# A change to a kernel

A Trainium2 kernel in raw Bass. Each change is traced through the code before it is run; then its result is given, and at the end why.

## The inputs

From the reference program:

~~~python
D_MODEL = 1024
BATCH = 1
SEQ = 2048
DEPTH = 1
CHUNK = 64
N_META = 16
HEAD_DIM = 64
A_HEADS = 8
A_KV_HEADS = 2
A_WINDOW = 128
A_WINDOW_CHUNKS = A_WINDOW // CHUNK
B_HEADS = 8
B_KV_RANK = 128
IDX_HEADS = 8
IDX_DIM = 64
TOPK_MAX = 256
B_Q_BLOCK = 64
D_FF = -(-8 * D_MODEL // (3 * 256)) * 256
DEEPNORM_ALPHA = (2 * DEPTH) ** 0.25
DEEPNORM_BETA = (8 * DEPTH) ** -0.25
A_Q = A_HEADS * HEAD_DIM
A_KV = A_KV_HEADS * HEAD_DIM
B_Q = B_HEADS * HEAD_DIM
IN_COLS = (A_Q, A_KV, A_KV, B_Q, B_KV_RANK, IDX_HEADS * IDX_DIM, IDX_DIM, IDX_HEADS, 2 * D_MODEL)
IN_WIDTH = sum(IN_COLS)
kernel_name = "hybrid_swa_sink_dsa_gated_deepnorm"
_drawn_inputs = setup_inputs
def setup_inputs(seed: int = 0) -> dict:
    key = jax.random.key(seed)
    ks = jax.random.split(key, 24)
    def nrm(k, shape, scale):
        return jax.random.normal(k, shape, jnp.float32) * scale
    beta = DEEPNORM_BETA
    return {
        "x": nrm(ks[0], (BATCH, SEQ, D_MODEL), 1.0),
        "meta_tokens": nrm(ks[1], (N_META, D_MODEL), 1.0),
        "ln0_g": 1.0 + nrm(ks[2], (D_MODEL,), 0.02),
        "ln0_b": nrm(ks[3], (D_MODEL,), 0.02),
        "w_in": nrm(ks[4], (DEPTH, D_MODEL, IN_WIDTH), D_MODEL ** -0.5),
        "b_gate": nrm(ks[5], (DEPTH, 2 * D_MODEL), 0.02),
        "kv_norm_g": 1.0 + nrm(ks[6], (DEPTH, B_KV_RANK), 0.02),
        "w_uk": nrm(ks[7], (DEPTH, B_HEADS, B_KV_RANK, HEAD_DIM), B_KV_RANK ** -0.5),
        "w_uv": nrm(ks[8], (DEPTH, B_HEADS, B_KV_RANK, HEAD_DIM), B_KV_RANK ** -0.5),
        "k_idx_g": 1.0 + nrm(ks[9], (DEPTH, IDX_DIM), 0.02),
        "k_idx_b": nrm(ks[10], (DEPTH, IDX_DIM), 0.02),
        "sinks": nrm(ks[11], (DEPTH, A_HEADS), 0.5),
        "w_o_a": nrm(ks[12], (DEPTH, A_Q, D_MODEL), A_Q ** -0.5 * beta),
        "w_o_b": nrm(ks[13], (DEPTH, B_Q, D_MODEL), B_Q ** -0.5 * beta),
        "w_out": nrm(ks[14], (DEPTH, D_MODEL, D_MODEL), D_MODEL ** -0.5 * beta),
        "ln1_g": 1.0 + nrm(ks[15], (DEPTH, D_MODEL), 0.02),
        "ln1_b": nrm(ks[16], (DEPTH, D_MODEL), 0.02),
        "w_ff_gate": nrm(ks[17], (DEPTH, D_MODEL, D_FF), D_MODEL ** -0.5),
        "w_ff_up": nrm(ks[18], (DEPTH, D_MODEL, D_FF), D_MODEL ** -0.5),
        "w_ff_down": nrm(ks[19], (DEPTH, D_FF, D_MODEL), D_FF ** -0.5 * beta),
        "ln2_g": 1.0 + nrm(ks[20], (DEPTH, D_MODEL), 0.02),
        "ln2_b": nrm(ks[21], (DEPTH, D_MODEL), 0.02),
    }
def setup_inputs(seed=0):
    import zlib
    import numpy as np
    out = dict(_drawn_inputs(seed))
    spreads = {}
    factors = {'meta_tokens': 8.0,
     'b_gate': 8.0,
     'kv_norm_g': 8.0,
     'k_idx_g': 5.134,
     'k_idx_b': 6.364,
     'sinks': 8.0,
     'ln1_g': 2.748,
     'ln1_b': 2.729,
     'ln2_g': 2.953,
     'ln2_b': 2.749}
    for name, (base, spread) in spreads.items():
        noise = np.random.default_rng([zlib.crc32(name.encode()), seed]).standard_normal(out[name].shape)
        drawn = base * np.exp(spread * noise) if base else spread * noise
        out[name] = __import__('jax').numpy.asarray(drawn.astype(out[name].dtype))
    for name, factor in factors.items():
        out[name] = (out[name] * factor).astype(out[name].dtype)
    return out
~~~

## The kernel

This version passes the check below. Parts that the changes do not touch are left out, as marked.

~~~python
from contextlib import ExitStack
import concourse.bass as bass
from concourse import mybir
ALU = mybir.AluOpType
ACT = mybir.ActivationFunctionType
AX = mybir.AxisListType.X
F32 = mybir.dt.float32
F32R = mybir.dt.float32r
I32 = mybir.dt.int32
BF16 = mybir.dt.bfloat16
P = 128
D = 1024
# ... lines 13 to 17 left out
HEADS = 8
DH = 64
# ... lines 20 to 22 left out
GROUP = 512
NG = SEQ // GROUP
TPG = GROUP // P
# ... lines 26 to 31 left out
SPLIT_CHUNKS = 16
GATE_COL = 1992
FIRST_CHUNKS, KEY_CHUNKS = [4, 5, 10, 15, 11, 12, 13, 14], 4
# ... lines 35 to 44 left out
IDX_AHEAD = 4 * HEADS
# ... lines 46 to 54 left out
def f32(ap):
    return ap.bitcast(F32)
class Scope(ExitStack):
# ... lines 58 to 64 left out
    def sem(self, name):
        self.all_sems.append(self.enter_context(self.nc.semaphore(f"{self.tag}_{name}")))
        return self.all_sems[-1]
    def sems(self, name, n=2):
        return [self.sem(f"{name}{i}") for i in range(n)]
# ... lines 70 to 73 left out
def make_identity(nc, pool, ident, ready):
    pool.memset(ident[:, :], 0.0)
    pool.drain()
    pool.affine_select(out=ident[:, :], in_=ident[:, :], compare_op=ALU.not_equal, fill=1.0, base=0,
# ... lines 78 to 80 left out
def blocks(t):
    many = -(-width(t) // 1024)
    size = -(-width(t) // many // META) * META
# ... lines 84 to 91 stand in the diff
    return units + [(c, g, left + many + k) for k, c in enumerate(OTHERS) for g in (0, 1)], LEFT + 2 * OTHERS, half
def piece_steps():
    def columns(n):
        m, (t, h), q = n + IDX_AHEAD, divmod(n, HEADS), (n + HEADS) // (2 * HEADS)
# ... lines 96 to 102 stand in the diff
        passed += columns(n) if n >= -IDX_AHEAD else 0
        due = KT * (n - FIRST_STEP + 1) if n < -IDX_AHEAD else lead + (many_in_all - lead) * passed / total + KT * (n > LAST_STEP - HEADS)
        m = n + IDX_AHEAD + 4
        if m >= 0 and m % HEADS == 0 and m < STEPS:
            due = max(due, KT * (m // HEADS + 4))
        many = max(0, min(int(due + 0.01), many_in_all) - done)
        if done < first_half:
            many = min(many, first_half - done)
            held_at = n if done + many == first_half else held_at
        elif n <= held_at + RELOAD_STEPS:
            many = 0
        steps[n] = range(done, done + min(many, KT))
        done = steps[n].stop
    assert done == many_in_all
    return steps
# ... lines 118 to 124 stand in the diff
def pieces_in(n):
    return [divmod(p, KT) for p in PIECE_STEPS.get(n, [])]
def units_in(n):
    return [u for u, c in pieces_in(n) if c == KT - 1]
def units_behind(n, lag):
    return units_in(n - lag) if n - lag < -IDX_AHEAD else units_in(n - lag - 1) if n - lag > -IDX_AHEAD else []
def project_and_select(nc, x, meta_tokens, ln0_g, ln0_b, w_in, b_gate, kv_norm_g, k_idx_g, k_idx_b, h0, proj, v_nat, h_kept, c_kept, dist_kept, late_score, w_uk, wuk_t):
    c_nat_kept, c_hi_kept, c_lo_kept = c_kept
    with Scope(nc, "pj") as s:
        h_hi, h_lo = [s.sb(f"h_hi{u}", [P, KT, GROUP], F32R) for u in range(2)], [s.sb(f"h_lo{u}", [P, KT, GROUP], F32R) for u in range(2)]
        ident = s.sb("ident", [P, P])
# ... lines 136 to 138 left out
        first_loaded = s.sems("first_loaded")
        of_units = (s.sems("w_loaded"), s.sem("hi_ready"), s.sem("lo_ready"), s.sem("acc_ready"), s.sem("acc_copied"), s.sems("stored", 3), s.sems("h_loaded"),
                    s.sem("g_loaded"), s.sem("key_loaded"), s.sem("nat_ready"), s.sem("square_ready"), s.sem("var_ready"), s.sem("rstd_ready"),
                    s.sem("norm_ready"), s.sem("back_ready"), s.sem("key_hi"), s.sem("key_lo"), s.sem("v_stored"), s.sems("n_stored"), s.sems("c_stored"))
        of_search = (s.sem("iota_ready"), s.sem("scale_ready"), s.sem("wi_loaded"), s.sem("wi_ready"), s.sem("widx_ready"), s.sem("qi_loaded"), s.sem("qi_hi"), s.sem("qi_lo"),
                     s.sem("idx_ready"), s.sem("rel_ready"), s.sem("rel_free"), s.sem("idx_done"), s.sems("count_ready"), s.sems("sign_ready"),
                     s.sems("cand_ready"), s.sems("kth_ready"), s.sem("fix_ready"), s.sem("fix_counted"), s.sem("dist_ready"), s.sem("dist_stored"))
# ... lines 146 to 148 left out
        with Scope(nc, "ln") as a:
            xt = [a.sb(f"x{u}", [P, D]) for u in range(2)]
            spare = [late_score[1][:, c // 2, c % 2 * D:c % 2 * D + D] for c in range(4)] + [late_score[0][:, c, 0:D] for c in range(2)]
            raws = [t[:, :, :] for t in raw] + [t.rearrange("p (k c) -> p k c", k=KT) for t in spare]
            hm_hi, hm_lo = a.sb("hm_hi", [P, KT, META], F32R), a.sb("hm_lo", [P, KT, META], F32R)
            held_hi = [a.sb(f"held_hi{c}", [P, KT, P], F32R) for c in range(len(FIRST_CHUNKS))]
            held_lo = [a.sb(f"held_lo{c}", [P, KT, P], F32R) for c in range(len(FIRST_CHUNKS))]
            hb = [a.sb(f"h{v}", [P, D]) for v in range(3)]
            gain, shift = a.sb("gain", [P, D]), a.sb("shift", [P, D])
            stats = [a.sb(f"stats{u}", [P, 2, 6]) for u in range(2)]
            mean_var = [a.sb(f"mv{u}", [P, 2]) for u in range(2)]
            var_eps = [a.sb(f"ve{u}", [P, 1]) for u in range(2)]
            rstd = [a.sb(f"rstd{u}", [P, 1]) for u in range(2)]
# ... lines 162 to 166 left out
            gain_loaded, shift_loaded = a.sem("gain_loaded"), a.sem("shift_loaded")
            zero_ready, zero_stored = a.sem("zero_ready"), a.sem("zero_stored")
            x_loaded, w_loaded = a.sems("x_loaded"), a.sems("w_loaded", len(FIRST_CHUNKS))
# ... lines 170 to 197 stand in the diff
                return 0 if g == NG else META + g * GROUP
            with nc.Block() as block:
                @block.sync
                def _(sp):
# ... lines 202 to 210 left out
                    def load_held(c):
                        sp.dma_start(raws[c], columns(FIRST_CHUNKS[c])).then_inc(w_loaded[c], 16)
                    def store_sum(k):
                        g, c = SUMS[k]
                        row, col = FIRST_CHUNKS[c] * P, PAD + first_column(g)
                        sp.wait_ge(acc_copied, k + 1)
                        sp.dma_start(proj[row:row + P, col:col + width_of(g)], part[k % 3][:, 0:width_of(g)]).then_inc(part_stored[k % 3], 16)
# ... lines 218 to 224 left out
                    sp.dma_start(shift[:, :], ln0_b.rearrange("(a d) -> a d", a=1).to_broadcast([P, D])).then_inc(shift_loaded, 16)
                    load_held(0)
                    sp.wait_ge(zero_ready, 1)
# ... lines 228 to 234 stand in the diff
                        if 0 < i < NF:
# ... lines 236 to 252 stand in the diff
                    for v in range(3):
                        sp.wait_ge(h_stored[v], 16 * len(range(v, NT, 3)))
                        sp.wait_ge(part_stored[v], 16 * len(range(v, len(SUMS), 3)))
                @block.gpsimd
                def _(pool):
                    make_identity(nc, pool, ident, id_ready)
# ... lines 259 to 261 left out
                    def inverse_root(i):
                        n, u = TOKENS[i][1], i % 2
                        pool.wait_ge(var_ready, i + 1)
                        pool.tensor_tensor(rstd[u][0:n, :], var_eps[u][0:n, :], half_ln[0:n, :], ALU.pow).then_inc(rstd_ready, 1)
# ... lines 266 to 270 left out
                    for i in range(NT):
                        inverse_root(i)
                        if i == 1:
# ... lines 274 to 282 stand in the diff
                @block.vector
                def _(dve):
                    def statistics(i):
                        n, u, v = TOKENS[i][1], i % 2, i % 3
                        dve.wait_ge(x_loaded[u], 16 * (i // 2 + 1))
                        for c in range(2):
                            dve.bn_stats(stats[u][0:n, c, :], xt[u][0:n, c * 512:c * 512 + 512])
# ... lines 290 to 294 left out
                        dve.tensor_scalar(var_eps[u][0:n, :], mean_var[u][0:n, 1:2], 1e-5, None, ALU.add).then_inc(var_ready, 1)
# ... lines 296 to 300 left out
                        dve.scalar_tensor_tensor(out=hb[v][0:n, :], in0=xt[u][0:n, :], scalar=mean_var[u][0:n, 0:1], in1=gain[0:n, :],
                                                 op0=ALU.subtract, op1=ALU.mult).then_inc(centered, 1)
                    def low_part(i):
# ... lines 304 to 312 stand in the diff
                @block.tensor
                def _(pe):
                    def turn(i):
# ... lines 316 to 319 left out
                        for c in range(KT):
                            last = pe.transpose(turned[i % 2][:, c, 0:n], hb[i % 3][0:n, c * P:c * P + P], ident[0:n, 0:n])
                        last.then_inc(turned_ready, 1)
# ... lines 323 to 329 stand in the diff
                        for e in range(KT):
                            last = matmul3(pe, acc[k % 4][:, 0:width_of(g)], held_hi[c][:, e, :], held_lo[c][:, e, :], hi[:, e, :], lo[:, e, :],
# ... lines 332 to 345 stand in the diff
                        act.wait_ge(w_loaded[c], 16)
                        act.activation(held_hi[c][:, :, :], raws[c], ACT.Copy).then_inc(held_hi_ready, 1)
                    def scale(i):
                        n, u = TOKENS[i][1], i % 2
                        act.wait_ge(centered, i + 1)
                        act.wait_ge(rstd_ready, i + 1)
                        act.activation(hb[i % 3][0:n, :], hb[i % 3][0:n, :], ACT.Copy, scale=rstd[u][0:n, :]).then_inc(scaled, 1)
                    def high_part(i):
                        n, g = TOKENS[i][1], i // TPG
                        act.wait_ge(turned_ready, i + 1)
                        if g in (2, 3):
                            act.wait_ge(acc_ready, NF * (g - 1))
                            act.wait_ge(kept_stored[g - 2], 32)
                        act.activation(split_of(h_hi, hm_hi, i), turned[i % 2][:, :, 0:n], ACT.Copy).then_inc(hi_ready, 1)
                    def copy_sum(k):
                        n = width_of(SUMS[k][0])
                        act.wait_ge(acc_ready, k + 1)
                        if k >= 3:
                            act.wait_ge(part_stored[k % 3], 16 * (k // 3))
                        else:
# ... lines 366 to 384 stand in the diff
            row = [a.sb(f"row{v}", [P, GROUP]) for v in range(3)]
            bias_rows = a.sb("bias_rows", [SPLIT_CHUNKS, P])
            ki_hi = a.sb("ki_hi", [P, L], F32R)
            kg, bias, stats, mean_var = a.sb("kg", [P, DH]), a.sb("bias", [P, SPLIT_CHUNKS]), a.sb("stats", [P, 6]), a.sb("mv", [P, 2])
            square, var_eps = a.sb("square", [P, 1]), a.sb("ve", [P, 2])
            ki_lo = a.sb("ki_lo", [P, L], F32R)
            kb, rstd, neg_scale, undo = a.sb("kb", [P, DH]), a.sb("rstd", [P, 2]), a.sb("neg_scale", [P, HEADS // 2]), a.sb("undo", [P, 2])
            count, wanted, sign = a.sb("count", [P, 2]), a.sb("wanted", [P, 2]), a.sb("sign", [P, 2])
            cg = a.sb("cg", [P, P])
            cin, kin, vin = a.sb("cin", [P, P]), a.sb("kin", [DH, P]), a.sb("vin", [P, P])
            cn, kn, vn = [a.sb(f"cn{u}", [P, P]) for u in range(2)], [a.sb(f"kn{u}", [P, 2, DH]) for u in range(2)], a.sb("vn", [P, P])
# ... lines 396 to 416 left out
            nat, back = a.ps("nat", [P, 512]), a.ps("back", [P, 512])
            big_i = [a.ps(f"big_i{u}", [P, 1024]) for u in range(2)]
            (w_loaded, hi_ready, lo_ready, acc_ready, acc_copied, stored, h_loaded, g_loaded, key_loaded, nat_ready, square_ready, var_ready,
             rstd_ready, norm_ready, back_ready, key_hi, key_lo, v_stored, n_stored, c_stored) = of_units
            (iota_ready, scale_ready, wi_loaded, wi_ready, widx_ready, qi_loaded, qi_hi, qi_lo, idx_ready, rel_ready, rel_free, idx_done, count_ready,
# ... lines 422 to 427 stand in the diff
                return [(a, min(size, width(t) - a)) for a in range(0, width(t), size)]
            idx_at = {item: i for i, item in enumerate((m, b) for m in range(STEPS) for b in range(len(cuts(m // HEADS))))}
# ... lines 430 to 452 left out
            with nc.Block() as block:
                @block.sync
                def _(sp):
                    sp.dma_start(wi_all[:, 0:EARLY], proj[R_WI:R_WI + HEADS, PAD + META:PAD + META + EARLY]).then_inc(wi_loaded, 16)
                    sp.dma_start(wuk.rearrange("r (h d) -> r h d", h=HEADS), w_uk[0].rearrange("h r d -> r h d")).then_inc(wi_loaded, 16)
                    sp.dma_start(bias_rows[:, :], b_gate[0].rearrange("(c p) -> c p", p=P)).then_inc(wi_loaded, 16)
                    sp.dma_start(cg[:, :], kv_norm_g.to_broadcast([P, P])).then_inc(g_loaded, 16)
                    sp.dma_start(kg[:, :], k_idx_g.to_broadcast([P, DH])).then_inc(g_loaded, 16)
                    sp.dma_start(kb[:, :], k_idx_b.to_broadcast([P, DH])).then_inc(g_loaded, 16)
                    def load_keys(j):
                        first, n = KEY_TILES[j]
                        if j:
                            sp.wait_ge(nat_ready, j)
# ... lines 466 to 474 left out
                    def load_qi(t):
# ... lines 476 to 478 left out
                        for half in range(2):
                            sp.dma_start(qi[half * DH:half * DH + DH, :, :],
# ... lines 481 to 489 stand in the diff
                        col = PAD + META + g * GROUP
                        sp.wait_ge(acc_copied, u + 1)
                        sp.dma_start(proj[chunk * P:chunk * P + P, col:col + GROUP], row[u % 3][:, :]).then_inc(stored[u % 3], 16)
                    def store_keys(j):
                        first, n = KEY_TILES[j]
# ... lines 495 to 497 left out
                    def store_natural(j):
                        first, n = KEY_TILES[j]
                        sp.wait_ge(square_ready, j + 1)
                        sp.dma_start(v_nat[first + PAD:first + PAD + n, :], vn[0:n, :]).then_inc(v_stored, 16)
                        sp.wait_ge(norm_ready, j + 1)
                        sp.dma_start(c_nat_kept[first:first + n, :], cn[j % 2][0:n, :]).then_inc(n_stored[j % 2], 16)
# ... lines 504 to 510 left out
                    for n in range(FIRST_STEP, LAST_STEP + 1):
                        m = n + IDX_AHEAD
                        for u in units_in(n):
# ... lines 514 to 516 left out
                            if u + 1 == 12:
                                for v in range(3):
                                    sp.wait_ge(stored[v], 16)
# ... lines 520 to 523 left out
                            if u == LATE_WI - 1:
# ... lines 525 to 527 left out
                            if 3 <= u < NK + 3:
                                store_keys(u - 3)
                            for r in range(2):
# ... lines 531 to 537 stand in the diff
                            for sem in done_with:
                                sp.sem_clear(sem)
                        if measured(n - 1) is not None:
                            store_distances(measured(n - 1))
                    store_row(len(UNITS) - 1)
                    for v in range(3):
                        sp.wait_ge(stored[v], 16 * len(range(v, len(UNITS), 3)))
# ... lines 545 to 550 left out
                def _(pool):
# ... lines 552 to 556 left out
                    def low_part(k, quarters=range(4)):
                        for e in quarters:
                            if e == 0:
                                pool.wait_ge(hi_ready, k + 1)
                            of = slice(2 * e, 2 * e + 2)
                            last = pool.tensor_tensor(w_lo[k % 2][:, of, :], raw[k % 2][:, of, :], f32(w_hi[k % 2][:, of, :]), ALU.subtract)
                            if e == 3:
                                last.then_inc(lo_ready, 1)
                    def low_parts(n, quarters):
                        for u in units_in(n):
                            k = UNITS[u][2]
                            if u == LAST_OF_LOAD[k] and k + 2 < len(LOADS):
                                low_part(k + 2, quarters)
                    def inverse_root(j):
                        rows = KEY_TILES[j][1]
                        pool.wait_ge(var_ready, j + 1)
                        pool.tensor_tensor(rstd[0:rows, :], var_eps[0:rows, :], half[0:rows, :], ALU.pow).then_inc(rstd_ready, 1)
                    def low_index(t):
                        pool.drain()
                        pool.wait_ge(qi_hi, t + 1)
                        pool.tensor_tensor(qi_2[t % 2][DH:P, :, :], qi[DH:P, :, :], f32(qi_2[t % 2][DH:P, :, :]), ALU.subtract).then_inc(qi_lo, 1)
# ... lines 578 to 669 left out
                            if r == ROUNDS - 1:
                                settle_first(q)
                    low_part(1)
# ... lines 673 to 681 stand in the diff
                        low_parts(n - 2, [1])
                        part_a(n, 1)
                        low_parts(n - 2, [2])
                        part_b(n, 1)
                        low_parts(n - 2, [3])
                        if m >= 0 and m % HEADS == 4 and m // HEADS + 1 < TILES:
                            low_index(m // HEADS + 1)
# ... lines 689 to 705 stand in the diff
                        if j:
                            pe.wait_ge(key_lo, j)
                        if j == LATE_WI - 2:
                            turn_late_wi()
                        pe.transpose(back[:, 0:n], cn[j % 2][0:n, :], ident[0:n, 0:n])
                        pe.transpose(back[:, P:P + n], kn[j % 2][0:n, :, :].rearrange("p a d -> p (a d)"), ident[0:n, 0:n]).then_inc(back_ready, 1)
# ... lines 712 to 727 left out
                    def index(m, b):
                        t, h = divmod(m, HEADS)
                        i = idx_at[m, b]
                        a0, wb = cuts(t)[b]
                        if h == 0 and b == 0:
                            pe.wait_ge(qi_lo, t + 1)
# ... lines 734 to 739 stand in the diff
                            pe.matmul(big_i[i % 2][:, a:a + n], qi_2[t % 2][:, h, :], ki_hi[:, cols], start=True, stop=False)
                            last = pe.matmul(big_i[i % 2][:, a:a + n], qi_2[t % 2][:, h, :], ki_lo[:, cols], start=False, stop=True)
                        last.then_inc(idx_ready, 1)
                    def turn_late_wi():
                        pe.wait_ge(wi_loaded, 64)
                        for t in range(EARLY // P, TILES):
                            at = 2 * P + (t - EARLY // P) * HEADS
                            pe.transpose(back[:, at:at + HEADS], wi_all[:, t * P:t * P + P], ident[0:HEADS, 0:HEADS])
                    def turn_constants():
# ... lines 749 to 753 left out
                        pe.transpose(back[:, P:P + SPLIT_CHUNKS], bias_rows[:, :], ident[0:SPLIT_CHUNKS, 0:SPLIT_CHUNKS]).then_inc(wi_ready, 1)
# ... lines 755 to 768 left out
                def _(act):
                    def high_part(k):
# ... lines 771 to 775 left out
                        act.activation(w_hi[k % 2][:, :, :], raw[k % 2][:, :, :], ACT.Copy).then_inc(hi_ready, 1)
                    def evacuate(u):
                        chunk, g, k = UNITS[u]
                        act.wait_ge(acc_ready, u + 1)
                        if u >= 3:
                            act.wait_ge(stored[u % 3], 16 * (u // 3))
                        if chunk < SPLIT_CHUNKS:
                            act.activation(row[u % 3][:, :], acc[u % 2][:, :], ACT.Copy).then_inc(acc_copied, 1)
# ... lines 784 to 786 left out
                    def squares(j):
                        n = KEY_TILES[j][1]
                        act.wait_ge(nat_ready, j + 1)
# ... lines 790 to 798 stand in the diff
                        if j >= 2:
                            act.wait_ge(c_stored[j % 2], 32 * (j // 2))
                        if j == LATE_WI - 2:
                            many = TILES - EARLY // P
                            act.activation(w_idx[:, EARLY // P:TILES, :], back[:, 2 * P:2 * P + many * HEADS].rearrange("p (t h) -> p t h", h=HEADS), ACT.Copy,
                                           scale=HEADS ** -0.5 * DH ** -0.5).then_inc(widx_ready, 1)
                        act.activation(ch[j % 2][:, 0:n], back[:, 0:n], ACT.Copy)
                        act.activation(ki_hi[:, first:first + n], back[:, P:P + n], ACT.Copy).then_inc(key_hi, 1)
                    def high_index(t):
                        act.wait_ge(qi_loaded, 32 * (t + 1))
                        act.activation(qi_2[t % 2][:, :, :], qi[:, :, :], ACT.Copy).then_inc(qi_hi, 1)
                    def rectify(m, b):
# ... lines 811 to 815 left out
                        act.activation(rel[i % RELS][:, 0:wb], big_i[i % 2][:, 0:wb], ACT.Relu).then_inc(rel_ready, 1)
                    def orient(q):
# ... lines 818 to 821 left out
                        act.activation(junk_s[:, 0:width(t)], score_of(t), ACT.Sign, accum_out=one(count, 1)).then_inc(count_ready[1], 1)
# ... lines 823 to 827 left out
                    def tally(q, r):
# ... lines 829 to 837 left out
                        act.activation(junk_s[:, 0:width(t)], score_of(t), ACT.Sign, bias=one(cand, 1), accum_out=one(count, 1)).then_inc(count_ready[1], 1)
# ... lines 839 to 848 left out
                    act.activation(w_idx[:, 0:EARLY // P, :], back[:, 0:EARLY // P * HEADS].rearrange("p (t h) -> p t h", h=HEADS), ACT.Copy,
                                   scale=HEADS ** -0.5 * DH ** -0.5)
# ... lines 851 to 877 left out
                            high_index(m // HEADS + 1)
                    for u in units_in(LAST_STEP):
                        evacuate(u)
# ... lines 881 to 889 stand in the diff
                        dve.tensor_scalar(var_eps[0:n, 1:2], mean_var[0:n, 1:2], 1e-5, None, ALU.add)
                        dve.tensor_scalar(var_eps[0:n, 0:1], square[0:n, :], 1.0 / P, 1e-6, ALU.mult, ALU.add)
                        dve.drain()
                        dve.sem_inc(var_ready, 1)
                        dve.wait_ge(rstd_ready, j + 1)
                        if j >= 2:
# ... lines 896 to 903 stand in the diff
                        dve.tensor_tensor(kn[j % 2][0:n, 0, :], kn[j % 2][0:n, 1, :], kb[0:n, :], ALU.add)
                        dve.drain()
                        dve.tensor_copy(kn[j % 2][0:n, 1, :], kn[j % 2][0:n, 0, :]).then_inc(norm_ready, 1)
                    def low_keys(j):
                        first, n = KEY_TILES[j]
# ... lines 909 to 927 left out
                    def orient(q):
                        if handed(q):
                            dve.wait_ge(kth_ready[0], handed(q))
                        dve.tensor_scalar(junk_v[:, 0:width(2 * q)], score_of(2 * q), 0.0, None, ALU.is_ge, ALU.add, accum_out=one(count, 0)).then_inc(count_ready[0], 1)
# ... lines 932 to 965 left out
                    def tally(q, r):
# ... lines 967 to 976 left out
                    def tally_fix(q):
                        t = 2 * q + 1
                        dve.wait_ge(fix_ready, q)
                        dve.tensor_scalar(greater[:, 0:width(t)], score_of(t), fix_cand[:, :], None, ALU.is_ge, ALU.add,
                                          accum_out=fix_count[:, :]).then_inc(fix_counted, 1)
# ... lines 982 to 1110 left out
def attention(nc, proj, v_nat, wuk_t, w_uv, sinks, attn, c_kept, dist_kept, score, done_with):
    c_nat_kept, c_hi_kept, c_lo_kept = c_kept
    with Scope(nc, "at") as s:
        ident = s.sb("ident", [P, P])
# ... lines 1115 to 1152 left out
        id_ready, const_ready, w_loaded, c_loaded = s.sem("id_ready"), s.sem("const_ready"), s.sem("w_loaded"), s.sems("c_loaded")
        iota_ready, iota_used = s.sem("iota_ready"), s.sem("iota_used")
        qa_loaded, qb_loaded, v_loaded, dist_loaded = s.sem("qa_loaded"), s.sem("qb_loaded"), s.sem("v_loaded"), s.sems("dist_loaded")
        q_scaled = s.sem("q_scaled")
        count_ready, sign_ready, cand_ready, kth_ready = s.sems("count_ready"), s.sems("sign_ready"), s.sems("cand_ready"), s.sems("kth_ready")
        fix_ready, fix_counted = s.sem("fix_ready"), s.sem("fix_counted")
        log_ready, log_free, u_ready, p_ready = s.sem("log_ready"), s.sem("log_free"), s.sem("u_ready"), s.sem("p_ready")
        turn_ready, turn_free, pt_free = s.sems("turn_ready"), s.sems("turn_free"), s.sems("pt_free", PT)
# ... lines 1161 to 1219 left out
        with nc.Block() as block:
            @block.sync
            def _(sp):
# ... lines 1223 to 1226 left out
                for half in range(2):
                    sp.dma_start(k_win[half * DH:half * DH + DH, :, 0:META],
                                 proj[R_KA:R_KA + P, PAD:PAD + META].rearrange("(k d) c -> d k c", d=DH)).then_inc(w_loaded, 16)
# ... lines 1230 to 1245 left out
                def load_window(t):
# ... lines 1247 to 1251 left out
                    for half in range(2):
                        sp.dma_start(k_win[half * DH:half * DH + DH, :, META:WA],
                                     proj[R_KA:R_KA + P, w0:w0 + WIN].rearrange("(k d) c -> d k c", d=DH)).then_inc(qa_loaded, 16)
# ... lines 1255 to 1286 left out
            def _(pool):
# ... lines 1288 to 1428 left out
            def _(pe):
# ... lines 1430 to 1462 left out
                def transpose(item):
                    u, k = turn_at[item]
                    kind, n, f = item
                    if kind == "window":
                        pe.wait_ge(exp_a, 4 * n + f + 1)
                    elif f == 0:
                        pe.wait_ge(p_ready, n + 1)
                    if k:
                        pe.wait_ge(turn_free[u], k)
                    if kind == "window":
                        for m in range(4):
                            h, b = 2 * f + m // 2, m % 2
                            last = pe.transpose(turn[u][0:WH, m * P:m * P + P], u_a[:, h, b * WH:b * WH + WH], ident[:, :])
                    else:
                        for m, (a, rows) in enumerate(fours(n // HEADS)[f]):
                            last = pe.transpose(turn[u][0:rows, m * P:m * P + P], u_b[n % 3][:, a:a + rows], ident[:, :])
                    last.then_inc(turn_ready[u], 1)
                def weigh(item):
                    u, k = turn_at[item]
                    v, _ = pt_at[item]
# ... lines 1483 to 1570 left out
            def _(act):
# ... lines 1572 to 1574 left out
                def latent_exp(n):
# ... lines 1576 to 1578 left out
                    act.activation(u_b[n % 3][:, 0:width(t)], u_b[n % 3][:, 0:width(t)], ACT.Exp, bias=min_b[:, c, len(blocks(t)) - 1:len(blocks(t))],
                                   scale=-1.0, accum_out=den_b[:, c:c + 1]).then_inc(p_ready, 1)
                def window_exp(t, n):
# ... lines 1582 to 1584 left out
                    for h in (2 * n, 2 * n + 1):
                        last = act.activation(u_a[:, h, :], u_a[:, h, :], ACT.Exp, bias=bias_a[:, h:h + 1], scale=2.0 ** -(h + 1),
                                              accum_out=den_a[:, h:h + 1])
# ... lines 1588 to 1625 left out
                def tally(q, r):
# ... lines 1627 to 1679 left out
            def _(dve):
# ... lines 1681 to 1790 left out
                def tally(q, r):
                    t = 2 * q
                    dve.wait_ge(cand_ready[0], r + 1 + nth(q, ROUNDS))
                    dve.tensor_scalar(junk_v[:, 0:width(t)], late(t), one(cand, 0), None, ALU.is_ge, ALU.add,
                                      accum_out=one(count, 0)).then_inc(count_ready[0], 1)
                def tally_fix(q):
                    t = 2 * q + 1
                    dve.wait_ge(fix_ready, 1 + nth(q, 1))
                    dve.tensor_scalar(junk_v[:, 0:width(t)], late(t), fix_cand[:, :], None, ALU.is_ge, ALU.add,
                                      accum_out=fix_count[:, :]).then_inc(fix_counted, 1)
# ... lines 1801 to 1854 left out
def mix_and_ffn(nc, proj, attn, h0, h1_turned_d, h1_nat, comb, f_kept, down_comb, w_o_a, w_o_b, w_out, ln1_g, ln1_b, w_gate, w_up, w_down,
                ln2_g, ln2_b, out, outer):
    with Scope(nc, "ff") as s:
        ident = s.sb("ident", [P, P])
# ... lines 1859 to 1876 left out
        stats, mean_var = s.sb("stats", [P, TPG, 2, 6]), s.sb("mv", [P, TPG, 2])
        half_stats = s.sb("half_stats", [P, TPG, 2, 6])
        var_eps, rstd, half = s.sb("ve", [P, TPG]), s.sb("rstd", [P, TPG]), s.sb("half", [P, 1])
# ... lines 1880 to 1948 left out
        after = NI * (NQ - 1)
# ... lines 1950 to 1988 left out
        with nc.Block() as block:
            @block.sync
            def _(sp):
# ... lines 1992 to 2070 left out
                def store_sum(it, j):
                    sp.wait_ge(fsum_ready, 4 * it + j + 1)
                    p, k = divmod(it, NI)
                    sp.dma_start(f_kept[p, DOWN.index(FSUMS[j])][:, k, :], fsums[:, j, :]).then_inc(fsum_stored[j], 16)
# ... lines 2075 to 2194 left out
            def _(pool):
# ... lines 2196 to 2198 left out
                def low_part(g, b):
                    u = b % 2
                    pool.wait_ge(hi_ready[u], use1(g, b) + 1)
                    if b < KT:
                        for d, src in block_parts(b):
                            last = pool.tensor_tensor(as_k(w_lo[u])[:, d, :], src, as_k(f32(w_hi[u]))[:, d, :], ALU.subtract)
                        last.then_inc(lo_ready[u], 1)
                    else:
                        pool.tensor_tensor(w_lo[u], raw[u], f32(w_hi[u]), ALU.subtract).then_inc(lo_ready[u], 1)
# ... lines 2208 to 2282 left out
            def _(act):
# ... lines 2284 to 2417 left out
                def scale(p, h, a):
                    act.wait_ge(centered2, norm_index(p, h, a) + 1)
                    act.wait_ge(rstd_ready, TPG * (NG + 2 * p + h) + a + 1)
                    act.activation(resid[h][:, a, :], resid[h][:, a, :], ACT.Copy, scale=rstd[:, a:a + 1]).then_inc(scaled2, 1)
# ... lines 2422 to 2515 left out
            def _(dve):
# ... lines 2517 to 2533 left out
                def add1(g):
                    dve.wait_ge(h0_loaded, 16 * (g + 1))
                    for a in range(TPG):
                        dve.wait_ge(sums_ready, TPG * g + a + 1)
                        for b in range(2):
                            part = resid[g % 2][:, a, b * GROUP:b * GROUP + GROUP]
                            last = dve.scalar_tensor_tensor(out=part, in0=part, scalar=ALPHA, in1=bank[:, 2 * a + b, :], op0=ALU.mult, op1=ALU.add)
# ... lines 2541 to 2558 left out
                def center(p, h, a):
                    stage, tile, last = NG + 2 * p + h, resid[h], (p, h) == (NPASS - 1, 1)
                    of = half_stats if last else stats
# ... lines 2562 to 2756 left out
            def _(pe):
# ... lines 2758 to 2880 left out
        outer.sems("stored", TPG + 1)
# ... lines 2882 to 2912 left out
~~~

## The check

Each version is built for the chip and then run in the instruction-level simulator with its race detector on. The run must end, and the outputs must be finite and agree with the reference within bounds. A version can fail by a data race, a semaphore race, a deadlock, NaN or inf, wrong values, a read of memory that it has not written, or a refusal by the build. The simulator fills memory that was never written with NaN and refuses most reads of bytes that still belong to an earlier tile.

## Change 1, to the kernel above

~~~diff
--- before.py
+++ after.py
@@ -84,8 +84,7 @@
     return [(a, min(size, width(t) - a)) for a in range(0, width(t), size)]
 def unit_order():
     many, left = len(OTHERS), len(LEFT)
-    units = [(c, 3, k) for k, c in enumerate(LEFT[:KEY_CHUNKS])]
-    units += [(c, g, KEY_CHUNKS + k) for k, c in enumerate(LEFT[KEY_CHUNKS:]) for g in (2, 3)]
+    units = [(c, NG - 1, k) for k, c in enumerate(LEFT)]
     units += [(c, g, left + k) for k, c in enumerate(OTHERS[:many - 2]) for g in (2, 3)]
     units += [(OTHERS[k], g, left + k) for g in (2, 3) for k in (many - 2, many - 1)]
     half = len(units)
@@ -96,7 +95,7 @@
         index = width(m // HEADS) + 200 if 0 <= m < STEPS else 0
         tally = 2 * width(2 * q + 2) + 3200 if 0 <= q < LATE - 1 else 0
         chosen = [1, 2, 1, 2, 1, 1, 1, 0][h] * width(t + 1) if 0 < t < 2 * LATE - 1 else 0
-        return 900 + 1.2 * index + tally + chosen
+        return max(2600, 900 + 1.2 * index + tally + chosen)
     steps, lead, passed, total = {}, KT * (-FIRST_STEP - IDX_AHEAD), 0, sum(columns(n) for n in range(-IDX_AHEAD, LAST_STEP + 1))
     done, many_in_all, first_half, held_at = 0, KT * len(UNITS), KT * FIRST_HALF, LAST_STEP
     for n in range(FIRST_STEP, LAST_STEP + 1):
@@ -118,7 +117,7 @@
 OTHERS = [0, 1, 2, 3, 6, 7, 8, 9] + list(range(SPLIT_CHUNKS, 2 * SPLIT_CHUNKS))
 LEFT = [10, 5, 15, 4, 11, 12, 13, 14]
 UNITS, LOADS, FIRST_HALF = unit_order()
-LEFT_UNITS, LATE_WI, EARLY = KEY_CHUNKS + 2 * (len(LEFT) - KEY_CHUNKS), 5, 3 * GROUP
+LATE_WI, EARLY = 5, 3 * GROUP
 LAST_OF_LOAD = {k: max(u for u, x in enumerate(UNITS) if x[2] == k) for k in range(len(LOADS))}
 LAST_OF_GROUP = {g: max(u for u, x in enumerate(UNITS) if x[1] == g) for g in range(NG)}
 PIECE_STEPS = piece_steps()
@@ -170,28 +169,24 @@
             var_ready, rstd_ready, centered, scaled, h_ready = a.sem("var_ready"), a.sem("rstd_ready"), a.sem("centered"), a.sem("scaled"), a.sem("h_ready")
             h_stored = a.sems("h_stored", 3)
             turned_ready, hi_ready, lo_ready = a.sem("turned_ready"), a.sem("hi_ready"), a.sem("lo_ready")
-            held_hi_ready, held_lo_ready = a.sem("held_hi_ready"), a.sem("held_lo_ready")
+            held_hi_ready, held_lo_ready = a.sem("held_hi_ready"), a.sems("held_lo_ready")
             acc_ready, acc_copied = a.sem("acc_ready"), a.sem("acc_copied")
             part_stored, kept_stored = a.sems("part_stored", 3), a.sems("kept_stored")
             next_hi_ready, next_lo_ready = of_units[1], of_units[2]
             TOKENS = [(META + P * i, P, P * i) for i in range(TILES)] + [(0, META, None)]
             NT, NF = len(TOKENS), len(FIRST_CHUNKS)
-            SUMS = [(g, c) for g in range(2) for c in range(NF)] + [(2, c) for c in range(KEY_CHUNKS)] + [(NG, c) for c in range(KEY_CHUNKS)]
-            BEHIND = {3: [0], 4: [1], 5: [2], 6: [3], 7: [4], 8: [5], 9: [6, 7, 8], 10: [9], 11: [10], 12: [11],
-                      13: [12, 13, 14, 15, 16], 14: [17], 15: [18], 16: [19, 20, 21, 22, 23]}
-            HELD = {4: [0], 5: [1], 6: [2], 7: [3], 8: [4], 9: [5], 10: [6, 7]}
-            COPIED_AHEAD = {12: [11, 12, 13]}
-            COPIED_BEHIND = BEHIND | {12: [], 13: [14, 15, 16]}
+            SUMS = [(g, c) for g in range(2) for c in range(NF)] + [(2, c) for c in range(3)]
+            SUMS += [x for c in range(KEY_CHUNKS) for x in ((2, c + 3), (NG, c))] + [(2, NF - 1)]
+            BEHIND = {i: [i - 3] for i in range(3, 9)} | {9: [6, 7, 8], 10: [9], 11: [10], 12: [11], 13: [12, 13, 14, 15, 16], 14: [17], 15: [18]}
+            BEHIND[NT - 1] = list(range(19, len(SUMS)))
+            HOLD = {2: [0], 3: [1], 4: [2], 5: [3], 6: [4], 7: [5], 8: [6, 7]}
+            HELD_POOL, HELD_DVE = {4: [0], 6: [2], 8: [4], 10: [6]}, {5: [1], 7: [3], 9: [5], 10: [7]}
+            COPIED_AHEAD = {12: [9, 10, 11]}
+            COPIED_BEHIND = {i: [i - 5] for i in range(5, 11)} | {11: [6, 7, 8], 12: [12], 13: [13, 14, 15], 14: [16], 15: [17], 16: [18]}
             def ready_at(g):
                 return min(TPG * (g + 1), NT)
             def split_of(tiles, meta, i):
                 return tiles[i // TPG % 2][:, :, i % TPG * P:i % TPG * P + P] if i < TILES else meta[:, :, :]
-            def sums_behind(i):
-                return BEHIND.get(i, [])
-            def held_in(i):
-                return HELD.get(i, [])
-            def held_ahead(i):
-                return [c for n in ((9, 10) if i == 2 * TPG else (i + 1,)) for c in held_in(n)] if i <= 2 * TPG else []
             def width_of(g):
                 return META if g == NG else GROUP
             def first_column(g):
@@ -228,7 +223,6 @@
                     sp.dma_start(proj[R_KA:R_KA + P, 0:PAD], zeros[:, 0:PAD]).then_inc(zero_stored, 16)
                     for half_cols in range(2):
                         sp.dma_start(v_nat[0:PAD, half_cols * 64:half_cols * 64 + 64], zeros[0:PAD, 0:PAD]).then_inc(zero_stored, 16)
-                    done = 0
                     for i in range(NT):
                         if i + 2 < NT:
                             load(i + 2)
@@ -236,17 +230,16 @@
                             load_held(i)
                         if i == 8:
                             for u in range(2):
-                                sp.wait_ge(held_lo_ready, u + 1)
+                                sp.wait_ge(held_lo_ready[u], 1)
                                 sp.dma_start(raw[u][:, :, :], columns(LOADS[u])).then_inc(first_loaded[u], 16)
                         store(i)
-                        for _ in COPIED_AHEAD.get(i - 1, []) + COPIED_BEHIND.get(i - 1, []):
-                            store_sum(done)
-                            done += 1
+                        for k in COPIED_AHEAD.get(i - 1, []) + COPIED_BEHIND.get(i - 1, []):
+                            store_sum(k)
                         if i == 6:
                             keep(0)
                         if i == 10:
                             keep(1)
-                    for k in range(done, len(SUMS)):
+                    for k in range(18, len(SUMS)):
                         store_sum(k)
                     for g in range(2):
                         sp.wait_ge(kept_stored[g], 32)
@@ -274,9 +267,9 @@
                             pool.wait_ge(shift_loaded, 16)
                         if i:
                             add_shift(i - 1)
-                        for c in held_in(i):
+                        for c in HELD_POOL.get(i, []):
                             pool.wait_ge(held_hi_ready, c + 1)
-                            pool.tensor_tensor(held_lo[c][:, :, :], raws[c], f32(held_hi[c][:, :, :]), ALU.subtract).then_inc(held_lo_ready, 1)
+                            pool.tensor_tensor(held_lo[c][:, :, :], raws[c], f32(held_hi[c][:, :, :]), ALU.subtract).then_inc(held_lo_ready[0], 1)
                     add_shift(NT - 1)
                     pool.wait_ge(next_hi_ready, 1)
                     pool.tensor_tensor(first_lo[:, :, :], raw[0][:, :, :], f32(first_hi[:, :, :]), ALU.subtract).then_inc(next_lo_ready, 1)
@@ -304,9 +297,16 @@
                         n = TOKENS[i][1]
                         dve.wait_ge(hi_ready, i + 1)
                         dve.tensor_tensor(split_of(h_lo, hm_lo, i), turned[i % 2][:, :, 0:n], f32(split_of(h_hi, hm_hi, i)), ALU.subtract).then_inc(lo_ready, 1)
+                    def held_low(c):
+                        dve.wait_ge(held_hi_ready, c + 1)
+                        dve.tensor_tensor(held_lo[c][:, :, :], raws[c], f32(held_hi[c][:, :, :]), ALU.subtract).then_inc(held_lo_ready[1], 1)
                     for i in range(NT):
                         statistics(i)
-                        if i >= 2:
+                        if 2 <= i < 2 * TPG + 2:
+                            low_part(i - 2)
+                        for c in HELD_DVE.get(i, []):
+                            held_low(c)
+                        if i >= 2 * TPG + 2:
                             low_part(i - 2)
                     low_part(NT - 2)
                     low_part(NT - 1)
@@ -323,7 +323,7 @@
                     def sums(k):
                         g, c = SUMS[k]
                         hi, lo = (hm_hi, hm_lo) if g == NG else (h_hi[g % 2], h_lo[g % 2])
-                        pe.wait_ge(held_lo_ready, c + 1)
+                        pe.wait_ge(held_lo_ready[c % 2], c // 2 + 1)
                         pe.wait_ge(lo_ready, ready_at(g))
                         if k >= 4:
                             pe.wait_ge(acc_copied, k - 3)
@@ -332,14 +332,10 @@
                                            e == 0, e == KT - 1)
                         last.then_inc(acc_ready, 1)
                     pe.wait_ge(id_ready, 1)
-                    done = 0
                     for i in range(NT):
                         turn(i)
-                        for _ in sums_behind(i):
-                            sums(done)
-                            done += 1
-                    for k in range(done, len(SUMS)):
-                        sums(k)
+                        for k in BEHIND.get(i, []):
+                            sums(k)
                 @block.scalar
                 def _(act):
                     def hold(c):
@@ -366,19 +362,22 @@
                             act.wait_ge(zero_stored, 48)
                         act.activation(part[k % 3][:, 0:n], acc[k % 4][:, 0:n], ACT.Copy).then_inc(acc_copied, 1)
                     scale(0)
+                    scale(1)
                     for i in range(NT):
-                        if i + 1 < NT:
-                            scale(i + 1)
-                        for c in held_ahead(i):
+                        if i + 2 < NT:
+                            scale(i + 2)
+                        for c in HOLD.get(i, []):
                             hold(c)
                         for k in COPIED_AHEAD.get(i, []):
                             copy_sum(k)
                         high_part(i)
-                        if i + 1 == NT:
+                        if i == NT - 1:
                             act.wait_ge(first_loaded[0], 16)
                             act.activation(first_hi[:, :, :], raw[0][:, :, :], ACT.Copy).then_inc(next_hi_ready, 1)
                         for k in COPIED_BEHIND.get(i, []):
                             copy_sum(k)
+                    for k in range(19, len(SUMS)):
+                        copy_sum(k)
             done_with = a.all_sems
         with Scope(nc, "se") as a:
             w_hi, w_lo = [first_hi, a.sb("w_hi", [P, KT, P], F32R)], [first_lo, a.sb("w_lo", [P, KT, P], F32R)]
@@ -422,6 +421,10 @@
              sign_ready, cand_ready, kth_ready, fix_ready, fix_counted, dist_ready, dist_stored) = of_search
             KEY_TILES = [(j, min(P, L - j)) for j in range(0, L, P)]
             NK = len(KEY_TILES)
+            def nat_of(j):
+                return big_i[1][:, 512:1024] if j in (1, 3) else nat
+            def nat_free(j):
+                return j - 1 if j in (2, 3, 4) else 0 if j == 1 else j
             def cuts(t):
                 many = 1 if width(t) < 400 else max(2, len(blocks(t)))
                 size = -(-width(t) // many // META) * META
@@ -481,9 +484,9 @@
                                          proj[R_QI:R_QI + 512, cols].rearrange("(h d) c -> d h c", d=DH)).then_inc(qi_loaded, 16)
                     def left_stored():
                         for v in range(3):
-                            sp.wait_ge(stored[v], 16 * len(range(v, LEFT_UNITS, 3)))
+                            sp.wait_ge(stored[v], 16 * len(range(v, len(LEFT), 3)))
                     def load_late_wi():
-                        sp.wait_ge(stored[UNITS.index((15, 3, 2)) % 3], 16)
+                        sp.wait_ge(stored[UNITS.index((15, NG - 1, 2)) % 3], 16)
                         sp.dma_start(wi_all[:, EARLY:SEQ], proj[R_WI:R_WI + HEADS, PAD + META + EARLY:LP]).then_inc(wi_loaded, 16)
                     def store_row(u):
                         chunk, g, k = UNITS[u]
@@ -531,7 +534,7 @@
                                 if u == LAST_OF_GROUP[r + 2]:
                                     load_group(r)
                         if m >= 0 and m % HEADS == 5 and m // HEADS + 2 < TILES:
-                            if m // HEADS + 2 == 2 * TPG:
+                            if m // HEADS + 2 == 3 * TPG:
                                 left_stored()
                             load_qi(m // HEADS + 2)
                         if n == STEPS // 2:
@@ -673,9 +676,13 @@
                     low_index(0)
                     for n in range(FIRST_STEP, LAST_STEP + 1):
                         m = n + IDX_AHEAD
+                        if n <= -IDX_AHEAD:
+                            low_parts(n - 2, range(4))
                         for u in units_behind(n, 1):
                             if u < NK:
                                 inverse_root(u)
+                        if n <= -IDX_AHEAD:
+                            continue
                         part_a(n, 0)
                         low_parts(n - 2, [0])
                         part_b(n, 0)
@@ -689,17 +696,15 @@
                 @block.tensor
                 def _(pe):
                     def turn_keys(j):
-                        n = KEY_TILES[j][1]
+                        n, out = KEY_TILES[j][1], nat_of(j)
                         if j == 0:
                             pe.wait_ge(widx_ready, 1)
                         pe.wait_ge(key_loaded, 48 * (j + 1))
-                        if j:
-                            pe.wait_ge(norm_ready, j)
-                        if j:
-                            pe.wait_ge(square_ready, j)
-                        pe.transpose(nat[0:n, 0:P], cin[:, 0:n], ident[:, :])
-                        pe.transpose(nat[0:n, 2 * P:2 * P + DH], kin[:, 0:n], ident[0:DH, 0:DH])
-                        pe.transpose(nat[0:n, P:2 * P], vin[:, 0:n], ident[:, :]).then_inc(nat_ready, 1)
+                        if nat_free(j):
+                            pe.wait_ge(norm_ready, nat_free(j))
+                        pe.transpose(out[0:n, 0:P], cin[:, 0:n], ident[:, :])
+                        pe.transpose(out[0:n, 2 * P:2 * P + DH], kin[:, 0:n], ident[0:DH, 0:DH])
+                        pe.transpose(out[0:n, P:2 * P], vin[:, 0:n], ident[:, :]).then_inc(nat_ready, 1)
                     def turn_back(j):
                         n = KEY_TILES[j][1]
                         pe.wait_ge(norm_ready, j + 1)
@@ -734,6 +739,8 @@
                             pe.wait_ge(key_lo, t + 2)
                         if i >= 2:
                             pe.wait_ge(rel_ready, i - 1)
+                        if i == 1:
+                            pe.wait_ge(norm_ready, 4)
                         for a in range(0, wb, 512):
                             n = min(512, wb - a)
                             cols = slice(a0 + a, a0 + a + n)
@@ -790,9 +797,9 @@
                         if j:
                             act.wait_ge(v_stored, 16 * j)
                             act.wait_ge(var_ready, j)
-                        act.activation(vn[0:n, :], nat[0:n, 0:P], ACT.Square, accum_out=square[0:n, :])
+                        act.activation(vn[0:n, :], nat_of(j)[0:n, 0:P], ACT.Square, accum_out=square[0:n, :])
                         act.drain()
-                        act.activation(vn[0:n, :], nat[0:n, P:2 * P], ACT.Copy).then_inc(square_ready, 1)
+                        act.activation(vn[0:n, :], nat_of(j)[0:n, P:2 * P], ACT.Copy).then_inc(square_ready, 1)
                     def high_keys(j):
                         first, n = KEY_TILES[j]
                         act.wait_ge(back_ready, j + 1)
@@ -881,9 +888,9 @@
                 @block.vector
                 def _(dve):
                     def normalize(j):
-                        n = KEY_TILES[j][1]
+                        n, of = KEY_TILES[j][1], nat_of(j)
                         dve.wait_ge(square_ready, j + 1)
-                        dve.bn_stats(stats[0:n, :], nat[0:n, 2 * P:2 * P + DH])
+                        dve.bn_stats(stats[0:n, :], of[0:n, 2 * P:2 * P + DH])
                         dve.drain()
                         dve.bn_aggr(mean_var[0:n, :], stats[0:n, :])
                         dve.drain()
@@ -896,8 +903,8 @@
                             dve.wait_ge(n_stored[j % 2], 16 * (j // 2))
                         if j >= 2:
                             dve.wait_ge(back_ready, j - 1)
-                        dve.scalar_tensor_tensor(out=cn[j % 2][0:n, :], in0=nat[0:n, 0:P], scalar=rstd[0:n, 0:1], in1=cg[0:n, :], op0=ALU.mult, op1=ALU.mult)
-                        dve.tensor_scalar(kn[j % 2][0:n, 1, :], nat[0:n, 2 * P:2 * P + DH], mean_var[0:n, 0:1], rstd[0:n, 1:2], ALU.subtract, ALU.mult)
+                        dve.scalar_tensor_tensor(out=cn[j % 2][0:n, :], in0=of[0:n, 0:P], scalar=rstd[0:n, 0:1], in1=cg[0:n, :], op0=ALU.mult, op1=ALU.mult)
+                        dve.tensor_scalar(kn[j % 2][0:n, 1, :], of[0:n, 2 * P:2 * P + DH], mean_var[0:n, 0:1], rstd[0:n, 1:2], ALU.subtract, ALU.mult)
                         dve.drain()
                         dve.tensor_tensor(kn[j % 2][0:n, 1, :], kn[j % 2][0:n, 1, :], kg[0:n, :], ALU.mult)
                         dve.drain()
~~~

### Trace

1. Hunks in diff order.
- `unit_order`: every LEFT chunk gets one unit, group 3 only.
- `columns`: weights floored at 2600.
- `LEFT_UNITS` is removed.
- "ln" tables: `held_lo_ready` becomes two semaphores. SUMS, BEHIND, HOLD, HELD_POOL, HELD_DVE, COPIED_AHEAD and COPIED_BEHIND are new.
- sync: the `raw` reload waits, the `store_sum` order and the tail from 18.
- gpsimd: only even `held_lo` chunks.
- vector: `held_low` for odd chunks.
- tensor: `sums` waits and BEHIND order.
- scalar: `scale` two ahead, HOLD, copies, a tail of copies from 19.
- "se": `nat_of`/`nat_free` place key tiles 1 and 3 in the second half of `big_i[1]`; `left_stored`, `load_late_wi` and the `3 * TPG` test; the pool `continue`; `turn_keys` waits; `index` wait at `i == 1`; `squares` and `normalize` read `nat_of(j)`.

2. Sizes: TPG = 512/128 = 4, SEQ = 2048, so NG = 4, TILES = 16, NT = 17, NF = 8. SUMS 0–7 are group 0, 8–15 group 1, 16–18 are (2,0..2), 19–26 alternate (2,3),(4,0),(2,4),(4,1),(2,5),(4,2),(2,6),(4,3), and 27 is (2,7). The length is 28. All eight chunks now have group 2 here, which matches LEFT keeping only group 3 later. BEHIND covers 0–5 at i = 3..8, 6–8 at 9, 9, 10, 11 at 10–12, 12–16 at 13, 17, 18, then 19–27 at 16. Nothing is missed.

3. Do the copies cover everything in order? `COPIED_BEHIND` gives 0 at i=5, 1 at 6, 2 at 7, 3 at 8, 4 at 9, 5 at 10, then 6,7,8 at 11. `COPIED_AHEAD[12]` gives 9,10,11; then 12 at 12, 13–15 at 13, 16, 17, 18 at 14–16, and 19–27 in the tail. Each is done once and in order. Sync stores 0–17 by i=16 (it reads tables at i-1 ≤ 15) and the rest from 18, so no store is lost.

4. Semaphore split for `held_lo_ready`. `sums` waits `held_lo_ready[c % 2]` for `c // 2 + 1`. Pool handles 0, 2, 4, 6 in order and the vector engine 1, 3, 5, 7, so each has one incrementing engine. The `raw` reload waits value 1 on [0] and [1], meaning chunks 0 and 1, which were held in raws[0] and raws[1]. That count is right.

5. First trips. ACT i=2 holds chunk 0 and pool i=4 makes its low part. PE i=3 runs turn(3), then sums(0), which needs lo_ready 4. low_part(3) is on the vector engine at i=5 after statistics(5), and it needs high_part(3), which ACT reaches after scale(5); that scale needs `centered` 6, given by statistics(5). No cycle shows here. The hidden waits of `statistics` and `load` are left out and not guessed.

6. Middle trip: is the two-iteration lag of the copies compatible with reusing `acc[k % 4]`? PE has `if k >= 4: pe.wait_ge(acc_copied, k - 3)`. So sums(4) needs 1 copy, sums(5) 2, sums(6) 3 and sums(7) 4.

7. ACT at i=8 runs scale(10), then hold(6) and hold(7). `COPIED_AHEAD.get(8, [])` is empty. Then comes `high_part(8)`, where g = 8 // 4 = 2, so `act.wait_ge(acc_ready, NF * (g - 1))` waits for acc_ready 8. That value is given by the `last.then_inc(acc_ready, 1)` of sums(7), the eighth sum. Only after it does the ACT stream reach `COPIED_BEHIND[8] = [3]`.

8. Copies issued before high_part(8): i=5 gives 0, i=6 gives 1, i=7 gives 2. `acc_copied` is therefore 3. sums(7) waits for 4, which is copy_sum(3), behind high_part(8) in the same queue. The Trainium skill's PSUM page states that the ScalarE queue is strict FIFO, so copy_sum(3) cannot overtake.

9. Could anything else raise `acc_copied`? Within this block the printed increment is in `copy_sum` alone, and it is called only from the two tables and the tail. The pool, vector and sync streams shown do not raise it. Could acc_ready reach 8 otherwise? Its increment is the one in `sums`; sums(6) yields 7 and sums(7) is held. Does PE issue sum 7 earlier or sum 8 first? `BEHIND[9] = [6, 7, 8]` runs in order.

10. Comparison with the earlier tables: copies followed BEHIND, so copies 0–4 came at i=3..7, five before high_part(8), and sums(7) was free. The analogous point at i=12 in the new version: high_part(12) needs acc_ready 16, sums(15) needs 12 copies, and 0–8 plus the ahead copies 9,10,11 make 12. That point closes, which confirms the count at i=8 is one short rather than a misreading.

11. Does the stall reach the end? ACT stands at acc_ready 8, PE at acc_copied 4. Vector then stalls at low_part(8), needing hi_ready 9. Sync never completes its stores. Nothing releases the pair.

12. Remaining places. `nat_of`: tile 2 reuses `nat` after norm_ready 1 (tile 0), tile 3 reuses big_i[1] after norm_ready 2 (tile 1), tile 4 waits 3, tile 5 waits 5. For the tiles that the `norm_ready` count covers, the dropped `square_ready` wait is implied, since `normalize` waits `square_ready` j+1 before it can raise norm_ready. The first use of big_i[1], at i == 1, waits norm_ready 4, past tile 3. The pool `continue` at n ≤ -IDX_AHEAD skips part_a and part_b; their bodies are left out.

13. Forecast: the stall at ACT high_part(8) against PE sums(7) is a two-wait cycle fixed by program order and should occur on every schedule. No earlier fault shows in the printed lines. The run is expected to deadlock.

Verdict before the run: it deadlocks (chance of passing: 3 in 100).

### Result

The version deadlocked.

~~~text
DeadlockException: Deadlock detected!
simulate(): machine quiescent with 45 timeline(s) still parked — deadlock:
  core 0 I-122: parked on SemWait { wait: SyncWait { sync_type: semaphore, id: 187, ant_name: Some("ln_acc_copied"), wait_mode: sem_ge_imm, wait_value: Some(4), wait_reg: None }, receive_overhead_ns: 0 }
  core 0 I-1537: parked on SemWait { wait: SyncWait { sync_type: semaphore, id: 186, ant_name: Some("ln_acc_ready"), wait_mode: sem_ge_imm, wait_value: Some(8), wait_reg: None }, receive_overhead_ns: 4 }
  core 0 I-278: parked on SemWait { wait: SyncWait { sync_type: semaphore, id: 172, ant_name: Some("ln_var_ready"), wait_mode: sem_ge_imm, wait_value: Some(12), wait_reg: None }, receive_overhead_ns: 35 }
  core 0 I-453: parked on SemWait { wait: SyncWait { sync_type: semaphore, id: 181, ant_name: Some("ln_hi_ready"), wait_mode: sem_ge_imm, wait_value: Some(9), wait_reg: None }, receive_overhead_ns: 7 }
  core 0 I-825: parked on SemWait { wait: SyncWait { sync_type: semaphore, id: 187, ant_name: Some("ln_acc_copied"), wait_mode: sem_ge_imm, wait_value: Some(4), wait_reg: None }, receive_overhead_ns: 29 }
[cut]
~~~

## Trying a fix

Steps 7 and 8 found this: `ln_acc_ready` 8 is the wait of `high_part(8)`, and `ln_acc_copied` 4 that of `sums(7)`. `COPIED_BEHIND[8]` set it off. The repair must issue `copy_sum(3)` before `high_part(8)`; `COPIED_AHEAD` does that without moving another copy.

~~~diff
--- before.py
+++ after.py
@@ -182,6 +182,6 @@
             HOLD = {2: [0], 3: [1], 4: [2], 5: [3], 6: [4], 7: [5], 8: [6, 7]}
             HELD_POOL, HELD_DVE = {4: [0], 6: [2], 8: [4], 10: [6]}, {5: [1], 7: [3], 9: [5], 10: [7]}
-            COPIED_AHEAD = {12: [9, 10, 11]}
-            COPIED_BEHIND = {i: [i - 5] for i in range(5, 11)} | {11: [6, 7, 8], 12: [12], 13: [13, 14, 15], 14: [16], 15: [17], 16: [18]}
+            COPIED_AHEAD = {8: [3], 12: [9, 10, 11]}
+            COPIED_BEHIND = {i: [i - 5] for i in range(5, 11)} | {8: [], 11: [6, 7, 8], 12: [12], 13: [13, 14, 15], 14: [16], 15: [17], 16: [18]}
             def ready_at(g):
                 return min(TPG * (g + 1), NT)
~~~

`copy_sum(3)` needs `acc_ready` 4 from trip 6 and the store of sum 0, which sync issues in its trip 6, so both come earlier. `sums(7)` then frees `high_part(8)`. Sync still stores sum 3 in trip 9, and the later counts close: copy 4 frees `sums(8)`, and copies 9 to 11 free `sums(15)`. The risk is a second fault in the "se" block, which the first run never reached and whose lines are partly left out. Chance of passing: 77 in 100.

The patched version passed the check.

The pass confirms that issuing `copy_sum(3)` before `high_part(8)` breaks the cycle, and that no second fault stops the run in the "se" block; no version ran on a chip. The patch cures the fault. It gives up only the later place of copy 3 behind `high_part(8)`; every other copy keeps its place. The change's other hunks ran together, so none is proven alone.

## Why change 1 failed

The rule comes from the code's wait values, with the in-order activation queue: every copy that an awaited sum needs has to be issued before the wait for that sum. In the kernel before the change, copies followed `BEHIND` up to trip 11, so copies 0 to 4 preceded `high_part(8)`. A chip would hang too, since the cycle lies in program order and semaphore counts (not run).

The trace in hindsight. Steps 7 and 8 decided it, and both hold. Step 10's check at trip 12 holds as well, and the patch leaves it unchanged. The patched version's pass closes for the simulator the doubt of step 5 about hidden waits in `statistics` and `load`, and that of step 12 about the bodies of `part_a` and `part_b`; both steps rested partly on left-out lines.

To carry over. When evacuation copies are delayed relative to the matmuls they release, count, at each wait on a matmul semaphore in the copying engine's in-order stream, the copies issued before it against the copies that the awaited matmul itself requires.
